# A change to a kernel

A Trainium2 kernel in raw Bass. Each change is traced through the code before it is run; then its result is given, and at the end why.

## The inputs

From the reference program:

~~~python
D_MODEL = 1024
BATCH = 1
SEQ = 512
DEPTH = 1
D_MIX = D_MODEL
HG_HEADS = 4
HG_DK = 128
HG_DV = 128
HG_WIDTH = HG_HEADS * HG_DV
HG_CHUNK = 64
SA_HEADS = 4
SA_HEAD_DIM = 64
SA_WIDTH = SA_HEADS * SA_HEAD_DIM
IDX_HEADS = 8
IDX_DIM = 32
IDX_TOPK_MAX = 256
IDX_TOPK_DIV = 4
Q_BLOCK = 128
CV_WIDTH = D_MIX - HG_WIDTH - SA_WIDTH
CV_WIDTH_FILTER = 31
D_FF = 4 * D_MODEL
N_MOD = 6
EPS = 1e-6
NEG_BIG = -1e30
TINY = 1e-30
IN_SIZES = (
    HG_HEADS * HG_DK,
    HG_HEADS * HG_DK,
    HG_WIDTH,
    HG_WIDTH,
    SA_WIDTH,
    SA_WIDTH,
    SA_WIDTH,
    IDX_HEADS * IDX_DIM,
    IDX_DIM,
    IDX_HEADS,
    2 * CV_WIDTH,
)
D_IN = sum(IN_SIZES)
DEPTH_2 = 2
N_MIXERS = 2
RMS_EPS = 1e-6
LN_EPS = 1e-5
CHUNK = 128
A_WIDTH = 2 * D_MODEL
A_GROUPS = 8
A_GROUP_DIM = A_WIDTH // A_GROUPS
B_WIDTH = 3 * D_MODEL // 2
B_HEADS = 12
B_HEAD_DIM = B_WIDTH // B_HEADS
CONV_WIDTH = 4
RG_C = 8.0
N_A_LAYERS = (DEPTH_2 + 1) // 2
N_B_LAYERS = DEPTH_2 // 2
def setup_inputs(seed=0):
    out = dict(first_inputs(seed))
    for name, value in second_inputs(seed + 1).items():
        if name != "x":
            out[name + "_2"] = value
    return out
def setup_inputs(seed=0):
    import zlib
    import numpy as np
    out = dict(_drawn_inputs(seed))
    spreads = {}
    factors = {'norm_mix_w': 4.0,
     'hg_onorm_w': 6.915,
     'cv_b': 23.832,
     'cv_ln_w': 30.001,
     'cv_ln_b': 64.0,
     'a_ln_w_2': 4.4,
     'a_ln_b_2': 8.0,
     'a_b_s_2': 3.26,
     'b_gate_a_b_2': 62.244,
     'b_gate_x_b_2': 31.39,
     'norm_mlp_w': 6.442}
    for name, (base, spread) in spreads.items():
        noise = np.random.default_rng([zlib.crc32(name.encode()), seed]).standard_normal(out[name].shape)
        drawn = base * np.exp(spread * noise) if base else spread * noise
        out[name] = __import__('jax').numpy.asarray(drawn.astype(out[name].dtype))
    for name, factor in factors.items():
        out[name] = (out[name] * factor).astype(out[name].dtype)
    return out
~~~

## The kernel

This version passes the check below. Parts that the changes do not touch are left out, as marked.

~~~python
from contextlib import ExitStack
import concourse.bass as bass
from concourse import mybir
P = 128
ALU = mybir.AluOpType
ACT = mybir.ActivationFunctionType
F32 = mybir.dt.float32
F32R = mybir.dt.float32r
I32 = mybir.dt.int32
AX_X = mybir.AxisListType.X
TOK = 512
D = 1024
# ... lines 13 to 29 left out
RING = 4
LEAD = 3
# ... lines 32 to 56 left out
STREAM = [t for k in range(KT) for t in (ADA_PE[k], ADA_DVE[k])] + [("w", u) for u in range(LEAD)]
for _u in range(N_IN + KT - LEAD):
    STREAM += [("w", _u + LEAD)] + [ADA_DVE[n] for n in ADA_AT.get(_u, ())]
# ... lines 60 to 63 left out
U_V = U_FF + 64
U_UG = U_V + 16
U_B = U_UG + 48
U_BOUT = U_B + 2 * B_HEADS
U_END = U_BOUT + 16
H_MIX, H_OMIX, H_FF, H_HID, H_SGU, H_Y, H_RG, H_YB = 0, 8, 16, 24, 56, 64, 80, 88
# ... lines 70 to 91 left out
assert all(sum(b in r for rs in ROUNDS_AT.values() for r in rs) == TOPK // 8 for b in (1, 2, 3))
PRODUCTS_AT = {5: 2, 6: 4, 7: 4, 8: 3, 9: 3, 10: 2, 11: 2, 12: 3, 13: 3, 14: 3, 15: 5, 16: 5, 17: 5, 18: 5, 19: 5, 20: 5, 21: 1}
N_PRODUCTS = CVT * (TAPS - 1)
assert sum(PRODUCTS_AT.values()) == N_PRODUCTS
# ... lines 96 to 102 left out
class Chain:
# ... lines 104 to 109 left out
    def wait(self, value=None):
# ... lines 111 to 114 left out
    def loop(self, i, start, steps, first=0):
        self.n = start + (i - first) * steps if first else start + i * steps
def build(nc, a, out):
    with ExitStack() as ctx:
# ... lines 119 to 122 left out
        banks = ctx.enter_context(nc.psum_tensor("banks", [P, 8, TOK], F32))
        xT = sb("xT", [P, KT, TOK])
        h_hi = sb("h_hi", [P, KT, TOK], F32R)
# ... lines 126 to 202 left out
        e0 = sb("e0", [P, 2, TOK], F32, sg)
# ... lines 204 to 207 left out
        e1 = sb("e1", [P, 2, TOK], F32, sg)
        e2 = sb("e2", [P, 2, TOK], F32, sg)
# ... lines 210 to 228 left out
        w_used = sem("w_used")
# ... lines 230 to 232 left out
        h_hi_made = sem("h_hi_made")
        h_ready = sem("h_ready")
# ... lines 235 to 261 left out
        ssq_zero, relu_sq, v_gelu, wsum_made = sem("ssq_zero"), sem("relu_sq"), sem("v_gelu"), sem("wsum_made")
# ... lines 263 to 267 left out
        v_copied, v_aff, v_inner, v_tanh, v_stat = sem("v_copied"), sem("v_aff"), sem("v_inner"), sem("v_tanh"), sem("v_stat")
        v_var, v_root, vh_made, mixed = sem("v_var"), sem("v_root"), sem("vh_made"), sem("mixed")
        u_sq, u_inner, u_tanh, g_sig = sem("u_sq"), sem("u_inner"), sem("u_tanh"), sem("g_sig")
        ug_made, ugp_made, y_out = sem("ug_made"), sem("ugp_made"), sem("y_out")
# ... lines 272 to 283 left out
        def hi_unit(act, u, i=0):
            d = raw_index(u)
            act.wait_ge(raw_in[d % RING], 16 * (d // RING + 1) + 16 * i)
            if u >= RING:
                act.wait_ge(w_used, u - RING + 1 + RING * i)
            src, dst = raw[:, d % RING, :], w_hi[:, u % RING, :]
            if u == 2:
                for s, t in index_parts(src, dst):
                    ins = act.activation(t, s, ACT.Copy)
                ins.then_inc(split_hi, 1)
            else:
                act.activation(dst, src, ACT.Copy).then_inc(split_hi, 1)
        def lo_unit(dve, u, i=0):
            d = raw_index(u)
            dve.wait_ge(split_hi, u + 1 + RING * i)
            src, hi, dst = raw[:, d % RING, :], w_hi[:, u % RING, :].bitcast(F32), w_lo[:, u % RING, :]
            if u == 2:
                for (s, t), (_, h) in zip(index_parts(src, dst), index_parts(src, hi)):
                    ins = dve.tensor_tensor(t, s, h, ALU.subtract)
                ins.then_inc(split_lo, 1)
            else:
                dve.tensor_tensor(dst, src, hi, ALU.subtract).then_inc(split_lo, 1)
# ... lines 306 to 313 left out
        def three(pe, dst, l_hi, l_lo, r_hi, r_lo, first, last):
            pe.matmul(dst, l_hi, r_hi, start=first, stop=False)
# ... lines 316 to 347 left out
        def _(sp):
# ... lines 349 to 385 left out
            def stream(base, count, source, gate_tiles=False):
                with sp.Fori(0, count // RING) as i:
# ... lines 388 to 394 left out
                    for s in range(2 * gate_tiles):
                        sp.wait_ge(g2_used, s + 1 + 2 * i)
                        sp.dma_start(ada2[:, s, :], a["ada_w"][0][bass.ds(i * 2 * P + s * P, P), 5 * D:6 * D])\
# ... lines 398 to 402 left out
            for half in range(2):
                stream(U_FF + 32 * half, 16,
                       lambda i, j: (rows(w1, 0, D)[:, :, bass.ds(i * 4 * P + (16 * half + j) * P, P)], P), half == 0)
                stream(U_FF + 32 * half + 16, 16,
                       lambda i, j: (rows(w2, (16 * half + 8 * (j % 2)) * P, (16 * half + 8 * (j % 2) + 8) * P)
                                     [:, :, bass.ds(i * 2 * P + (j // 2) * P, P)], P))
            wa = a["a_w_in_2"][0]
            stream(U_V, 16, lambda i, j: (rows(wa, 2 * P * j, 2 * P * (j + 1))[:, :, bass.ds(i * 512 + A_WIDTH, 512)], 512))
            wo = a["a_w_out_2"][0]
            for half in range(2):
                stream(U_UG + 24 * half, 16,
                       lambda i, j: (rows(wa, 0, D)[:, :, bass.ds(i * 2 * P + (8 * half + j // 2) * P
                                                                   + 2 * A_WIDTH * (j % 2), P)], P))
                stream(U_UG + 24 * half + 16, 8,
                       lambda i, j: (rows(wo, half * D, (half + 1) * D)[:, :, bass.ds(i * 4 * P + j * P, P)], P))
            wb = a["b_w_in_2"][0]
            stream(U_B, 2 * B_HEADS, lambda i, j: (rows(wb, 0, D)[:, :, bass.ds(i * 2 * P + (j // 2) * P + B_WIDTH * (j % 2), P)], P))
            wbo = a["b_w_out_2"][0]
            stream(U_BOUT, 16, lambda i, j: (rows(wbo, 6 * (j % 2) * P, (6 * (j % 2) + 6) * P)
                                             [:, :, bass.ds(i * 2 * P + (j // 2) * P, P)], P))
# ... lines 423 to 428 left out
        def _(pe):
# ... lines 430 to 460 left out
            def first_units(base, dst, ready, r_hi, r_lo, order=range(KT), between={}):
                for n, k in enumerate(order):
                    pe.wait_ge(h_ready, ready + n + 1)
                    for j, bank in enumerate(dst):
# ... lines 465 to 468 left out
                        if n == KT - 1:
                            last.then_inc(w_used, 1)
# ... lines 471 to 499 left out
            def in_unit(u):
                kind = W_IN_UNITS[u]
                pe.wait_ge(split_lo, u + 1)
                if kind[0] == "fm":
# ... lines 504 to 516 left out
                    for k in range(KT):
                        last = three(pe, banks[:, bank, :], unit(w_hi, u, P)[:, k, :], unit(w_lo, u, P)[:, k, :],
                                     h_hi[:, k, :], h_lo[:, k, :], k == 0, k == KT - 1)
                elif kind[0] == "tm2":
                    for t in range(TT):
                        if kind[2] == 0:
                            pe.wait_ge(evac, E_UNIT[U_HF + t])
                        for kk in range(2):
                            k = 2 * kind[2] + kk
                            last = three(pe, banks[:, HI_BANKS[t], :],
                                         h_hi[:, k, t * P:(t + 1) * P], h_lo[:, k, t * P:(t + 1) * P],
                                         unit(w_hi, u, 512)[:, kk, :], unit(w_lo, u, 512)[:, kk, :],
                                         k == 0, k == KT - 1)
                else:
                    for t in range(TT):
# ... lines 532 to 534 left out
                        for kk in range(4):
                            k = 4 * kind[2] + kk
                            l_hi, l_lo = h_hi[:, k, t * P:(t + 1) * P], h_lo[:, k, t * P:(t + 1) * P]
# ... lines 538 to 541 left out
                last.then_inc(w_used, 1)
# ... lines 543 to 741 left out
            first_units(0, (0, 1, 2), H_MIX, h_hi, h_lo)
# ... lines 743 to 745 left out
            def residual_product(i, base, units, nk, src_hi, src_lo, x0, ready=None, b0=0):
                for j in range(RING):
# ... lines 748 to 752 left out
                    for k in range(nk):
                        kk = (j % units) * nk + k
                        if ready is not None and t == 0:
                            pe.wait_ge(h_ready, ready + kk + 1)
                        last = three(pe, banks[:, b0 + t, :], unit(w_hi, u, P)[:, k, :], unit(w_lo, u, P)[:, k, :],
                                     src_hi[:, kk, :], src_lo[:, kk, :], kk == 0, kk == units * nk - 1)
                    last.then_inc(w_used, 1)
            def residual(base, count, *rest):
                with pe.Fori(0, count // RING) as i:
                    residual_product(i, base, *rest)
            first_units(U_OUT, W_OUT_BANKS[0:3], H_OMIX, h_hi, h_lo, OMIX_ORDER, {1: recurrence_means, 3: recurrence_spread})
            for j in range(3, KT):
# ... lines 765 to 768 left out
                for k in range(KT):
                    last = three(pe, banks[:, W_OUT_BANKS[j], :], unit(w_hi, u, P)[:, k, :], unit(w_lo, u, P)[:, k, :],
                                 h_hi[:, k, :], h_lo[:, k, :], k == 0, k == KT - 1)
                last.then_inc(w_used, 1)
# ... lines 773 to 780 left out
            def ff_unit(half, j, i=0):
# ... lines 782 to 784 left out
                for k in range(KT):
                    last = three(pe, banks[:, j, :], unit(w_hi, u, P)[:, k, :], unit(w_lo, u, P)[:, k, :],
                                 h_hi[:, k, :], h_lo[:, k, :], k == 0, k == KT - 1)
                last.then_inc(w_used, 1)
            for half in range(2):
                pe.wait_ge(x_new, X_FF + KT * half)
                if half == 0:
                    first_units(U_FF, (0, 1, 2), H_FF, h_hi, h_lo)
                    ff_unit(0, 3)
                with pe.Fori(1 - half, 4) as i:
# ... lines 795 to 806 left out
            def v_unit(g, j):
                u, b0 = U_V + 4 * g + j, 4 * (1 - g % 2)
                pe.wait_ge(split_lo, u + 1)
                for kk in range(2):
                    k = 2 * j + kk
                    if g == 0:
                        pe.wait_ge(h_ready, H_SGU + k + 1)
                    for t in range(TT):
                        last = three(pe, banks[:, b0 + t, :],
                                     h_hi[:, k, t * P:(t + 1) * P], h_lo[:, k, t * P:(t + 1) * P],
                                     unit(w_hi, u, 512)[:, kk, :], unit(w_lo, u, 512)[:, kk, :],
                                     k == 0, k == KT - 1)
                last.then_inc(w_used, 1)
# ... lines 820 to 853 left out
            for half in range(2):
                pe.wait_ge(x_new, X_AO + KT * half)
                def half_unit(cc, s, i):
                    u = U_UG + 24 * half + 2 * cc + s
# ... lines 858 to 862 left out
                    last.then_inc(w_used, 1)
                def mix(cc, i):
                    pe.wait_ge(vh_made, 8 * half + cc + 1 + 2 * i)
                    for t in range(TT):
                        last = pe.matmul(banks[:, 4 * (1 - cc) + 2, t * P:(t + 1) * P], vh[:, cc, t, :],
                                         wcT[:, bass.ds(i + 4 * half, 1), :].rearrange("p g t -> p (g t)"),
                                         start=True, stop=True)
                    last.then_inc(mixed, 1)
# ... lines 871 to 879 left out
                with pe.Fori(1 - half, 4) as i:
                    for cc in range(2):
                        pe.wait_ge(h_ready, H_Y + 8 * half + cc - 1 + 2 * i)
# ... lines 883 to 885 left out
                pe.wait_ge(h_ready, H_Y + 8 * half + 7)
                residual(U_UG + 24 * half + 16, KT, 1, KT, h_hi, h_lo, X_AO + KT * half, H_Y + 8 * half, 4)
# ... lines 888 to 890 left out
            def project(j, dst, read, i):
# ... lines 892 to 897 left out
                for k in range(KT):
                    last = three(pe, banks[:, dst, :], unit(w_hi, u, P)[:, k, :], unit(w_lo, u, P)[:, k, :],
                                 h_hi[:, k, :], h_lo[:, k, :], k == 0, k == KT - 1)
                last.then_inc(w_used, 1)
# ... lines 902 to 908 left out
            first_units(U_B, (0, 1, 4), H_RG, h_hi, h_lo)
            pe.wait_ge(split_lo, U_B + 4)
            for k in range(KT):
                last = three(pe, banks[:, 5, :], unit(w_hi, U_B + 3, P)[:, k, :], unit(w_lo, U_B + 3, P)[:, k, :],
                             h_hi[:, k, :], h_lo[:, k, :], k == 0, k == KT - 1)
            last.then_inc(w_used, 1)
            gates(0, 4, 0)
            gates(1, 6, 0)
            with pe.Fori(1, B_HEADS // 2) as i:
# ... lines 918 to 925 left out
            pe.wait_ge(h_ready, H_YB + B_HEADS - 2)
# ... lines 927 to 933 left out
            part(0, 0, 0, 6).then_inc(w_used, 1)
            part(2, 1, 0, 6)
            part(1, 0, 0, 4)
            pe.wait_ge(h_ready, H_YB + B_HEADS)
            part(1, 0, 4, 6).then_inc(w_used, 1)
            pe.wait_ge(split_lo, U_BOUT + 4)
            part(3, 1, 0, 1).then_inc(w_used, 1)
            part(3, 1, 1, 6).then_inc(w_used, 1)
            with pe.Fori(1, 4) as i:
# ... lines 943 to 963 left out
        def _(act):
            chain = Chain(act, s_act)
            def plain_wait():
                act.wait_ge(consts, 1)
# ... lines 968 to 970 left out
            act.activation(c_act[:, :], cT[:, :], ACT.Sigmoid).then_inc(c_sig, 1)
            for m in range(KT):
# ... lines 973 to 975 left out
                act.activation(sqb[:, m % 2, :], banks[:, m % 4, :], ACT.Square).then_inc(sq_made, 1)
                act.activation(xT[:, m, :], banks[:, m % 4, :], ACT.Copy).then_inc(x_new, 1)
# ... lines 978 to 984 left out
            def shifted(n0, shift):
                for k in range(KT):
                    act.wait_ge(h_scaled, n0 + k + 1)
                    if shift is None:
                        act.activation(h_hi[:, k, :], sqb[:, k % 2, :], ACT.Copy).then_inc(h_hi_made, 1)
                    else:
                        act.activation(h_hi[:, k, :], sqb[:, k % 2, :], ACT.Identity,
                                       bias=mod[:, shift + k:shift + k + 1]).then_inc(h_hi_made, 1)
            act.wait_ge(par_turned, 1)
            act.activation(par[:, :], banks[:, 4, 0:P_TILES * P], ACT.Copy).then_inc(par_ready, 1)
# ... lines 995 to 998 left out
            act.activation(row1[0:1, :].rearrange("p (b n) -> p b n", b=2), banks[0:1, 5:7, :], ACT.Copy)\
               .then_inc(rows_read, 1)
            for u in range(LEAD):
                hi_unit(act, u)
            act.wait_ge(mod_ready, 2)
            shifted(0, 0)
            def read_out(u):
# ... lines 1006 to 1009 left out
                act.wait_ge(w_used, u + 1)
                if kind[0] == "tm4":
                    for n, bank in enumerate(SV_BANKS):
                        act.activation(sv[:, 2 * n:2 * n + 2, :].rearrange("p t n -> p (t n)"), banks[:, bank, :], ACT.Copy)\
                           .then_inc(evac, 1)
                    return
                if kind[0] == "tm2":
                    for t, bank in enumerate(HI_BANKS):
                        act.activation(hv[:, t, :], banks[:, bank, :], ACT.Copy).then_inc(evac, 1)
                    return
                out_ = banks[:, UNIT_BANK[u], :]
                if kind[0] == "ikw":
                    act.activation(ikT[0:3 * IDX_D, :], banks[0:3 * IDX_D, UNIT_BANK[u], :], ACT.Copy)
                    act.activation(ikT[3 * IDX_D:, :], banks[0:IDX_D, UNIT_BANK[u], :], ACT.Copy)
                    act.activation(iwT, banks[3 * IDX_D:, UNIT_BANK[u], :], ACT.Copy,
                                   scale=float(IDX_HEADS * IDX_D) ** -0.5).then_inc(evac, 1)
                elif c in (C_IQ, C_IQ + P):
                    act.activation(iqT[:, (c - C_IQ) // P, :], out_, ACT.Copy).then_inc(evac, 1)
                elif c in (C_SQ, C_SQ + P):
                    act.activation(sqT[:, (c - C_SQ) // P, :], out_, ACT.Copy, scale=float(SA_D) ** -0.5).then_inc(evac, 1)
                elif c in (C_SK, C_SK + P):
                    act.activation(skT[:, (c - C_SK) // P, :], out_, ACT.Copy).then_inc(evac, 1)
                elif c >= C_CU:
                    m, gate = (c - C_CU) % CV // P, (c - C_CU) // CV
                    if gate:
                        act.activation(cacc[:, m, :], out_, ACT.Sigmoid).then_inc(evac, 1)
                    else:
                        act.activation(hpad[:, m, TAPS - 1:], out_, ACT.Copy).then_inc(evac, 1)
                elif c < C_HF:
                    h = c // P
                    chain.step(act.activation(hq[:, h, :], out_, ACT.Copy, scale=float(HG_D) ** -0.5))
                    act.activation(hk[:, h, :], out_, ACT.Sigmoid).then_inc(evac, 1)
                elif c < C_HI:
                    h = (c - C_HF) // P
                    act.wait_ge(score_added, 3 * IDX_HEADS)
                    chain.step(act.activation(hf[:, h, :], out_, ACT.Sigmoid))
                    act.wait_ge(q_made, h + 1)
                    act.activation(hk[:, h, :], out_, ACT.Sigmoid, scale=-1.0).then_inc(evac, 1)
                else:
# ... lines 1049 to 1052 left out
                    act.activation(sqb[:, h % 2, :], out_, ACT.Tanh, scale=0.5).then_inc(g_tanh, 1)
# ... lines 1054 to 1062 left out
            def product(n):
# ... lines 1064 to 1070 left out
                act.activation(weighted_tap(n), hpad[:, m, k:k + TOK], ACT.Copy, scale=pcol("cv_w", CVT * k + m))\
# ... lines 1072 to 1079 left out
            def read_turned(b):
# ... lines 1081 to 1083 left out
                if b == 0:
                    act.activation(pT[:, :, 0:P], banks[:, 6, :].rearrange("p (h n) -> p h n", n=P), ACT.Copy)\
                       .then_inc(pt_read, 1)
                elif b == 1:
                    act.activation(pT[:, :, P:3 * P], banks[:, 4:6, :].rearrange("p b (h n) -> p (b h) n", n=2 * P), ACT.Copy)\
                       .then_inc(pt_read, 1)
                else:
                    n = P * (b + 1)
                    act.activation(pT[:, 0:2, 0:n], banks[:, 4:6, 0:n], ACT.Copy)
                    act.activation(pT[:, 2:4, 0:n], banks[:, 6:8, 0:n], ACT.Copy).then_inc(pt_read, 1)
            def read_first_o():
                act.wait_ge(pv_made, 2)
                act.activation(omix[:, 4:6, 0:2 * P].rearrange("p k (b n) -> p k b n", b=2),
                               banks[:, 2, :].rearrange("p (b k n) -> p k b n", b=2, k=2), ACT.Copy).then_inc(ob_made, 2)
            def read_o(b):
                act.wait_ge(pv_made, b + 1)
                act.activation(omix[:, 4:6, b * P:(b + 1) * P],
                               banks[:, 2, 0:2 * P].rearrange("p (k n) -> p k n", n=P), ACT.Copy).then_inc(ob_made, 1)
            def place_near():
                act.wait_ge(far_zero, 1)
                act.wait_ge(lev_read, N_NEAR)
                for r0 in range(0, P, BLOCK):
                    r = slice(r0, r0 + BLOCK)
                    act.activation(hA[r, :, :, r].rearrange("p h c i -> p (h c) i"), near[r, :, :], ACT.Copy)
            def read_level(l):
                b = LEVELS[l - 1]
                act.wait_ge(lev_made, l + 1)
                for j0 in range(0, P, 2 * b):
                    r, c = slice(j0, j0 + b), slice(j0 + b, j0 + 2 * b)
                    ins = act.activation(hA[r, :, :, c].rearrange("p h c i -> p (h c) i"),
                                         banks[r, 4:8, :].rearrange("p h (c i) -> p (h c) i", i=P)[:, :, c], ACT.Copy)
                ins.then_inc(lev_read, 1)
            def read_keys(c):
# ... lines 1117 to 1119 left out
                act.activation(hKT[:, c % 2, :, :], banks[:, (3, 7, 3)[c], :].rearrange("p (h k) -> p h k", h=HG_HEADS), ACT.Copy)\
                   .then_inc(kt_made, 1)
            def square_out(h):
                act.wait_ge(o_made, h + 1)
                act.activation(hq[:, h, :], banks[:, OUT_BANKS[h], :], ACT.Square).then_inc(osq_made, 1)
            def omix_hi(n):
# ... lines 1126 to 1132 left out
                act.activation(h_hi[:, k, :], omix[:, k, :], ACT.Copy).then_inc(h_hi_made, 1)
            def follow(u):
                if u == U_CU:
                    act.wait_ge(iw_turned, 1)
                    act.activation(iw[:, :, :], banks[:, 2, 0:TT * IDX_D].rearrange("p (t n) -> p t n", t=TT)
                                   [:, :, IDX_D - IDX_HEADS:], ACT.Copy).then_inc(iw_made, 1)
# ... lines 1139 to 1144 left out
                if u == U_ATT:
                    for m in range(CVT):
                        act.wait_ge(cen_made, m + 1)
                        act.activation(hpad[:, m, 0:TOK], cacc[:, m, :], ACT.Square).then_inc(csq_made, 1)
# ... lines 1149 to 1162 left out
                if u == U_ATT + 5:
# ... lines 1164 to 1168 left out
                    hi_unit(act, U_OUT + LEAD)
# ... lines 1170 to 1172 left out
            def lead(u):
# ... lines 1174 to 1178 left out
                if u == U_ATT + 4:
                    for m in range(CVT):
                        act.wait_ge(cn_made, m + 1)
                        chain.link(act.activation(hpad[:, m, 0:TOK], cacc[:, m, :], ACT.Tanh, bias=clb[:, m:m + 1], scale=0.5))
# ... lines 1183 to 1187 left out
            for u in range(N_IN):
                hi_unit(act, u + LEAD)
# ... lines 1190 to 1202 left out
            def residual(base, count, units, x0, q0=None, leads=True, scaled=False):
                def turn(i, lead):
                    for j in range(RING):
                        if lead or j + LEAD < RING:
                            hi_unit(act, base + j + LEAD, i)
                        if (j + 1) % units == 0 and q0 is not None:
# ... lines 1209 to 1211 left out
                            x = xT[:, bass.ds(i * per + t, 1), :].rearrange("p a n -> p (a n)")
                            plain_wait()
                            act.activation(sqb[:, t % 2, :], x, ACT.Square).then_inc(sq_made, 1)
                            if scaled:
                                w = par[:, bass.ds(i * per + (PCOL["final_norm_w"] + t), 1)]
                                act.wait_ge(sq2_added, t + 1 + per * i)
                                plain_wait()
                                act.activation(relu[:, t % 2, :], x, ACT.Square, scale=w).then_inc(sq1_made, 1)
                                plain_wait()
                                act.activation(h_hi[:, bass.ds(i * per + t, 1), :].rearrange("p a n -> p (a n)"), x, ACT.Copy,
                                               scale=scale4[:, bass.ds(i * per + t, 1)]).then_inc(h_hi_made, 1)
                if leads:
                    with act.Fori(0, count // RING) as i:
                        turn(i, True)
                else:
                    with act.Fori(0, count // RING - 1) as i:
                        turn(i, True)
                    turn(count // RING - 1, False)
            for j in range(KT):
                if j:
                    hi_unit(act, U_OUT + j + LEAD)
                act.wait_ge(x_new, X_OUT + j + 1)
                act.wait_ge(sq_added, Q_OUT + j - 1)
                act.activation(sqb[:, j % 2, :], xT[:, j, :], ACT.Square).then_inc(sq_made, 1)
# ... lines 1236 to 1240 left out
            for half in range(2):
                with act.Fori(0, 4) as i:
                    for j in range(RING):
                        u = U_FF + 32 * half + j
                        n = 16 * half + j
                        hi_unit(act, u + LEAD, i)
                        act.wait_ge(w_used, u + 1 + RING * i)
                        act.wait_ge(h_ready, H_HID + n - 1 + RING * i)
                        act.activation(relu[:, j % 2, :], banks[:, j, :], ACT.Relu).then_inc(evac, 1)
                        act.wait_ge(evac, E_FF + n + 1 + RING * i)
                        plain_wait()
                        act.activation(hid_hi[:, bass.ds(i * RING + j, 1), :].rearrange("p a n -> p (a n)"),
                                       relu[:, j % 2, :], ACT.Square).then_inc(h_hi_made, 1)
                if half == 1:
                    act.wait_ge(ws_turned, 1)
                    act.activation(wcT[:, :, :].rearrange("p (b g) t -> p b (g t)", b=2), banks[:, 4:6, :], ACT.Copy)\
# ... lines 1257 to 1259 left out
                chain.link(act.activation(junk[:, :], eps_c[:, 0:1], ACT.Sqrt))
                act.wait_ge(mean2_made, 1)
                act.activation(rs1[:, :], banks[:, 3, 0:TT], ACT.Sqrt, bias=eps_c[:, 0:1]).then_inc(root_made, 1)
                act.activation(rs[:, :], rs[:, :], ACT.Sqrt, bias=eps_c[:, 2:3]).then_inc(root_made, 1)
            def v_spread():
                act.wait_ge(spread_made, 3)
                act.activation(rstd[:, :], banks[:, 0, :], ACT.Copy).then_inc(spread_read, 1)
                act.activation(e2[:, 0, :], banks[:, 1, :], ACT.Copy).then_inc(spread_read, 1)
            for g in range(4):
                for j in range(4):
                    hi_unit(act, U_V + 4 * g + j + LEAD)
                    if g == 0 and j == 0:
                        v_roots()
                    if g == 0 and j == 2:
                        v_spread()
                for k in V_NORMS[g]:
                    act.wait_ge(h_scaled, S_SGU + k + 1)
                    act.activation(n_hi[:, k, :], sqb[:, k % 2, :], ACT.Copy).then_inc(n_hi_made, 1)
                act.wait_ge(w_used, U_V + 4 * g + 4)
                for t in range(TT + 1):
                    n, bank = 4 * g + t, 4 * (1 - g % 2) + t
                    if t < TT:
                        act.activation(vt[:, t, 512 * g:512 * (g + 1)], banks[:, bank, :], ACT.Copy, scale=rs[:, t:t + 1])\
                           .then_inc(v_copied, 1)
                        act.wait_ge(v_stat, V0 + n - 1)
                        act.activation(e0[:, t % 2, :], banks[:, bank, :], ACT.Square, scale=rs[:, t:t + 1]).then_inc(evac, 1)
# ... lines 1286 to 1310 stand in the diff
            act.wait_ge(sp_abs, 1)
            act.activation(spt[:, 1, :], spt[:, 0, :], ACT.Exp, scale=-1.0).then_inc(sp_exp, 1)
            act.wait_ge(pad_zero, 1)
            act.wait_ge(sp_ready, 1)
            def read_x(cc, i):
                act.wait_ge(w_used, U_B + 2 * cc + 1 + RING * i)
                act.activation(xbp[:, cc, B_TAPS:], banks[:, 4 * cc, :], ACT.Copy).then_inc(evac, 1)
            def read_gates(cc, i):
                act.wait_ge(gates_made, cc + 1 + 2 * i)
                plain_wait()
                act.activation(t_r[:, cc, :], banks[:, 4 * cc + 2, :], ACT.Sigmoid,
                               bias=par[:, bass.ds(i * 2 + (PCOL["b_gate_a_b_2"] + cc), 1)]).then_inc(evac, 1)
                plain_wait()
                act.activation(t_i[:, cc, :], banks[:, 4 * cc + 3, :], ACT.Sigmoid,
                               bias=par[:, bass.ds(i * 2 + (PCOL["b_gate_x_b_2"] + cc), 1)]).then_inc(evac, 1)
            def read_g(cc, i):
                act.wait_ge(w_used, U_B + 2 * cc + 2 + RING * i)
                act.activation(t_sg[:, cc, :], banks[:, 4 * cc + 1, :], ACT.Sigmoid).then_inc(g_sig, 1)
            def decay_curves(i):
                for cc in range(2):
                    act.wait_ge(evac, E_RG + (4, 6)[cc] + 6 * i)
                    plain_wait()
                    act.activation(t_a[:, cc, :], t_r[:, cc, :], ACT.Exp,
                                   scale=spt[:, 1, bass.ds(i * 2 + cc, 1)]).then_inc(ra_made, 1)
                for cc in range(2):
                    act.wait_ge(ra_made, cc + 1 + 2 * i)
                    plain_wait()
                    act.activation(t_r[:, cc, :], t_r[:, cc, :], ACT.Tanh,
                                   scale=spt[:, 4, bass.ds(i * 2 + cc, 1)]).then_inc(rt_made, 1)
# ... lines 1340 to 1342 left out
            def yb_high(cc, i):
                act.wait_ge(yb_out, cc + 1 + 2 * i)
                plain_wait()
                act.activation(yb_hi[:, bass.ds(i * 2 + cc, 1), :].rearrange("p a n -> p (a n)"), t_b[:, cc, :],
                               ACT.Copy).then_inc(h_hi_made, 1)
            def turn(i, before):
                hi_unit(act, U_B + LEAD, i)
# ... lines 1350 to 1352 left out
                hi_unit(act, U_B + 1 + LEAD, i)
                hi_unit(act, U_B + 2 + LEAD, i)
# ... lines 1355 to 1360 left out
                hi_unit(act, U_B + 3 + LEAD, i)
# ... lines 1362 to 1364 left out
            with act.Fori(1, B_HEADS // 2) as i:
# ... lines 1366 to 1374 left out
            for t in range(TT):
                act.wait_ge(fin_turned, 1)
                act.activation(y_tok[:, t, 0:512], banks[:, 2 + t, :], ACT.Copy, scale=rs[:, t:t + 1]).then_inc(y_made, 1)
        @block.vector
        def _(dve):
# ... lines 1380 to 1427 left out
            def normalised(n, r0, scale, shift):
# ... lines 1429 to 1434 left out
                def low(k):
                    dve.wait_ge(h_hi_made, r0 + k + 1)
                    t, hi = sqb[:, k % 2, :], h_hi[:, k, :].bitcast(F32)
# ... lines 1438 to 1442 left out
                    ins.then_inc(h_ready, 1)
                if shift is not None:
                    dve.wait_ge(mod_ready, 2 if n == 1 else 5)
                for k in range(KT):
                    if k >= 2:
                        dve.wait_ge(h_ready, r0 + k - 1)
# ... lines 1449 to 1452 left out
                    if n == 1 and k < LEAD:
                        lo_unit(dve, k)
# ... lines 1455 to 1589 left out
            def omix_lo(n):
                k = OMIX_ORDER[n]
                dve.wait_ge(h_hi_made, H_OMIX + n + 1)
                dve.tensor_tensor(h_lo[:, k, :], omix[:, k, :], h_hi[:, k, :].bitcast(F32), ALU.subtract).then_inc(h_ready, 1)
# ... lines 1594 to 1598 left out
            def slot(u):
                lo_unit(dve, u + LEAD)
# ... lines 1601 to 1653 left out
            lo_unit(dve, U_OUT + LEAD)
# ... lines 1655 to 1665 left out
            def residual(base, count, units, x0, q0=None, gate=None, leads=True, scaled=False, last=False, b0=0):
                per = RING // units
                def turn(i, lead):
                    for j in range(RING):
                        if lead or j + LEAD < RING:
                            lo_unit(dve, base + j + LEAD, i)
                        if (j + 1) % units == 0:
                            t = j // units
                            dve.wait_ge(w_used, base + j + 1 + RING * i)
                            x = xT[:, bass.ds(i * per + t, 1), :].rearrange("p a n -> p (a n)")
                            if gate is None:
                                ins = dve.tensor_tensor(x, x, banks[:, b0 + t, :], ALU.add)
                            else:
                                ins = dve.scalar_tensor_tensor(x, banks[:, b0 + t, :], mod[:, bass.ds(i * per + (gate + t), 1)],
# ... lines 1680 to 1685 left out
                            if last:
                                w = par[:, bass.ds(i * per + (PCOL["norm_f_w_2"] + t), 1)]
                                dve.wait_ge(x_new, x0 + t + 1 + per * i)
                                dve.tensor_scalar(x, x, w, None, ALU.mult).then_inc(fin_scaled, 1)
                            if scaled:
# ... lines 1691 to 1694 left out
                                k = bass.ds(i * per + t, 1)
                                dve.wait_ge(h_hi_made, H_SGU + t + 1 + per * i)
                                dve.scalar_tensor_tensor(h_lo[:, k, :].rearrange("p a n -> p (a n)"), x, scale4[:, k],
                                                         h_hi[:, k, :].rearrange("p a n -> p (a n)").bitcast(F32),
                                                         ALU.mult, ALU.subtract).then_inc(h_ready, 1)
                if leads:
                    with dve.Fori(0, count // RING) as i:
                        turn(i, True)
                else:
                    with dve.Fori(0, count // RING - 1) as i:
# ... lines 1705 to 1707 left out
            for j in range(KT):
                if j:
                    lo_unit(dve, U_OUT + j + LEAD)
                for n in ADA_AT.get(N_IN + j, ()):
                    ada_tile(n)
                dve.wait_ge(w_used, U_OUT + j + 1)
# ... lines 1714 to 1728 left out
            for half in range(2):
                with dve.Fori(0, 4) as i:
                    for j in range(RING):
                        n = 16 * half + j
                        lo_unit(dve, U_FF + 32 * half + j + LEAD, i)
                        dve.wait_ge(evac, E_FF + n + 1 + RING * i)
                        dve.wait_ge(h_ready, H_HID + n - 1 + RING * i)
                        dve.tensor_tensor(relu2[:, j % 2, :], relu[:, j % 2, :], relu[:, j % 2, :], ALU.mult)\
                           .then_inc(relu_sq, 1)
                        if half == 0 and j % 2:
# ... lines 1739 to 1741 left out
                            dve.scalar_tensor_tensor(acc2[:, :], ada2[:, s, :], c_act[:, bass.ds(i * 2 + s, 1)], acc2[:, :],
                                                     ALU.mult, ALU.add).then_inc(g2_used, 1)
                        dve.wait_ge(relu_sq, n + 1 + RING * i)
                        dve.wait_ge(h_hi_made, H_HID + n + 1 + RING * i)
                        dve.tensor_tensor(hid_lo[:, bass.ds(i * RING + j, 1), :].rearrange("p a n -> p (a n)"),
                                          relu2[:, j % 2, :],
                                          hid_hi[:, bass.ds(i * RING + j, 1), :].rearrange("p a n -> p (a n)").bitcast(F32),
                                          ALU.subtract).then_inc(h_ready, 1)
# ... lines 1750 to 1771 left out
            def v_norms(ks):
# ... lines 1773 to 1777 left out
                for k in ks:
# ... lines 1779 to 1785 left out
                    dve.scalar_tensor_tensor(xT[:, k, :], xT[:, k, :], pcol("final_norm_w", k), e2[:, 0, :], ALU.mult, ALU.mult)\
                       .then_inc(x_new, 1)
                low(ks[-1])
            for g in range(4):
                for j in range(4):
                    lo_unit(dve, U_V + 4 * g + j + LEAD)
                    if g == 0 and j == 0:
                        v_roots()
                    if g == 0 and j == 1:
                        mask_sums()
                if V_NORMS[g]:
                    v_norms(V_NORMS[g])
                for t in range(TT + 1):
                    if t < TT:
                        n = 4 * g + t
                        e, v = e0[:, t % 2, :], vt[:, t, 512 * g:512 * (g + 1)]
                        dve.wait_ge(evac, E_V + n + 1)
                        dve.wait_ge(v_copied, n + 1)
                        dve.tensor_scalar(e, e, GELU_C * GELU_A, GELU_C, ALU.mult, ALU.add).then_inc(v_aff, 1)
                        dve.wait_ge(v_aff, n + 1)
                        dve.tensor_tensor(e, e, v, ALU.mult).then_inc(v_inner, 1)
                    if t:
                        n = 4 * g + t - 1
                        e, v = e0[:, (t - 1) % 2, :], vt[:, t - 1, 512 * g:512 * (g + 1)]
                        dve.wait_ge(v_tanh, n + 1)
                        dve.scalar_tensor_tensor(v, e, 1.0, v, ALU.add, ALU.mult).then_inc(v_gelu, 1)
                        dve.wait_ge(v_gelu, n + 1)
                        dve.bn_stats(vst[:, t - 1, g, :], v).then_inc(v_stat, 1)
# ... lines 1814 to 1819 stand in the diff
                for t in range(TT):
                    ins = dve.tensor_scalar(vh[:, cc, t, :], vt[:, t, bass.ds(i * 2 * P + c * P, P)],
                                            vmv[:, t, 0:1], vrs[:, t:t + 1], ALU.subtract, ALU.mult)
                ins.then_inc(vh_made, 1)
# ... lines 1824 to 1833 stand in the diff
                    dve.wait_ge(u_aff, c + 1 + 2 * i)
                    dve.tensor_tensor(e, e, banks[:, 4 * (1 - cc), :], ALU.mult).then_inc(u_inner, 1)
                    dve.scalar_tensor_tensor(eb[:, cc, :], wsum[:, bass.ds(i + 4 * half, 1), :].rearrange("p g t -> p (g t)"),
                                             par[:, bass.ds(i * 2 + (PCOL["a_ln_b_2"] + c), 1)],
                                             bsp[:, bass.ds(i + 4 * half, 1), :].rearrange("p g t -> p (g t)"),
                                             ALU.mult, ALU.add).then_inc(eb_made, 1)
                    lo_unit(dve, u + 1 + LEAD, i)
                    dve.wait_ge(u_tanh, c + 1 + 2 * i)
                    dve.scalar_tensor_tensor(e, e, 1.0, banks[:, 4 * (1 - cc), :], ALU.add, ALU.mult).then_inc(u_gelu, 1)
                    dve.wait_ge(g_sig, c + 1 + 2 * i)
                    dve.tensor_tensor(e1[:, cc, :], e1[:, cc, :], banks[:, 4 * (1 - cc) + 1, :], ALU.mult).then_inc(ug_made, 1)
                    dve.wait_ge(mixed, c + 1 + 2 * i)
                    dve.wait_ge(eb_made, c + 1 + 2 * i)
                    dve.scalar_tensor_tensor(e2[:, cc, :].rearrange("p (n t) -> p n t", t=P),
                                             banks[:, 4 * (1 - cc) + 2, :].rearrange("p (n t) -> p n t", t=P),
                                             lnw2[:, bass.ds(i * 2 + c, 1)],
                                             eb[:, cc, :].unsqueeze(1).broadcast_to([P, TT, P]),
                                             ALU.mult, ALU.add).then_inc(s_mixed, 1)
                    dve.wait_ge(s_mixed, c + 1 + 2 * i)
                    dve.wait_ge(ugp_made, c + 1 + 2 * i)
                    dve.tensor_tensor(e2[:, cc, :], e2[:, cc, :], e, ALU.mult).then_inc(y_out, 1)
                    dve.wait_ge(y_out, c + 1 + 2 * i)
                    dve.wait_ge(h_hi_made, H_Y + c + 1 + 2 * i)
                    k = bass.ds(i * 2 + cc, 1)
# ... lines 1858 to 1871 stand in the diff
            dve.wait_ge(x_new, X_BO)
            chain.link(dve.tensor_scalar(m_, lam, -1.0, 0.0, ALU.mult, ALU.max))
            chain.link(dve.tensor_scalar(s_, lam, 0.0, None, ALU.max))
            dve.tensor_tensor(s_, s_, m_, ALU.add).then_inc(sp_abs, 1)
            normalised(5, H_RG, lambda k: pcol("norm_w_2", KT + k), None)
            new_sum(5)
            dve.memset(xbp[:, :, 0:B_TAPS], 0.0).then_inc(pad_zero, 1)
            dve.wait_ge(sp_exp, 1)
            chain.link(dve.tensor_scalar(s_, e_, 2.0, None, ALU.add))
            chain.link(dve.reciprocal(s_, s_))
            chain.link(dve.tensor_tensor(s_, s_, e_, ALU.mult))
            chain.link(dve.tensor_tensor(q_, s_, s_, ALU.mult))
            chain.link(dve.tensor_scalar(o_, q_, 1.0 / 17, None, ALU.mult))
            for k in (15, 13, 11, 9, 7, 5, 3):
                chain.link(dve.scalar_tensor_tensor(o_, o_, 1.0 / k, q_, ALU.add, ALU.mult))
            chain.link(dve.scalar_tensor_tensor(o_, o_, 1.0, s_, ALU.add, ALU.mult))
            chain.link(dve.scalar_tensor_tensor(o_, o_, 2.0, m_, ALU.mult, ALU.add))
            chain.link(dve.tensor_scalar(e_, o_, -RG_C, None, ALU.mult))
            dve.tensor_scalar(o_, o_, RG_C / 2, None, ALU.mult).then_inc(sp_ready, 1)
            def conv(cc, i, first=False):
                dve.wait_ge(evac, E_RG + cc + 1 + 6 * i)
                if not first:
                    dve.wait_ge(gates_made, cc - 1 + 2 * i)
                    dve.wait_ge(ix_made, cc - 1 + 2 * i)
                for k in range(B_TAPS):
                    src = xbp[:, cc, 1 + k:1 + k + TOK]
                    w = par[:, bass.ds(i * 2 + (PCOL["b_conv_w_2"] + B_HEADS * k + cc), 1)]
                    if k == 0:
                        ins = dve.tensor_scalar(xc[:, cc, :], src, w, par[:, bass.ds(i * 2 + (PCOL["b_conv_b_2"] + cc), 1)],
# ... lines 1901 to 1926 left out
            def gated(cc, i):
                dve.wait_ge(evac, E_RG + (4, 6)[cc] + 6 * i)
                dve.tensor_tensor(t_i[:, cc, :], t_i[:, cc, :], xc[:, cc, :], ALU.mult).then_inc(ix_made, 1)
                dve.wait_ge(g_sig, 2 * KT + cc + 1 + 2 * i)
                dve.tensor_tensor(t_g[:, cc, :], t_sg[:, cc, :], banks[:, 4 * cc + 1, :], ALU.mult).then_inc(gg_made, 1)
            def yb_low(cc, i):
                dve.wait_ge(h_hi_made, H_YB + cc + 1 + 2 * i)
                k = bass.ds(i * 2 + cc, 1)
                dve.tensor_tensor(yb_lo[:, k, :].rearrange("p a n -> p (a n)"), t_b[:, cc, :],
                                  yb_hi[:, k, :].rearrange("p a n -> p (a n)").bitcast(F32),
                                  ALU.subtract).then_inc(h_ready, 1)
            def turn(i, before):
                lo_unit(dve, U_B + LEAD, i)
# ... lines 1940 to 1942 left out
                lo_unit(dve, U_B + 1 + LEAD, i)
                lo_unit(dve, U_B + 2 + LEAD, i)
# ... lines 1945 to 1950 left out
                lo_unit(dve, U_B + 3 + LEAD, i)
                gated(1, i)
            turn(0, None)
            with dve.Fori(1, B_HEADS // 2) as i:
# ... lines 1955 to 1968 left out
        def _(pool):
# ... lines 1970 to 2053 left out
            for half in range(2):
                with pool.Fori(0, 4) as i:
                    for cc in range(2):
# ... lines 2057 to 2059 left out
                        pool.tensor_tensor(e0[:, cc, :], e0[:, cc, :], e1[:, cc, :], ALU.mult).then_inc(ugp_made, 1)
            pool.wait_ge(x_new, X_BO)
            def load_gates(cc, i):
                for n, name in enumerate(("b_gate_a_w_2", "b_gate_x_w_2")):
                    w = a[name][0][bass.ds(i * 2 + cc, 1), :, :].rearrange("h i j -> (h i) j")
# ... lines 2065 to 2067 left out
            with pool.Fori(0, B_HEADS // 2 - 1) as i:
# ... lines 2069 to 2090 left out
~~~

## The check

Each version is built for the chip and then run in the instruction-level simulator with its race detector on. The run must end, and the outputs must be finite and agree with the reference within bounds. A version can fail by a data race, a semaphore race, a deadlock, NaN or inf, wrong values, a read of memory that it has not written, or a refusal by the build. The simulator fills memory that was never written with NaN and refuses most reads of bytes that still belong to an earlier tile.

## Change 1, to the kernel above

~~~diff
--- before.py
+++ after.py
@@ -1286,25 +1286,36 @@
                     if t:
                         act.wait_ge(v_inner, n)
                         act.activation(e0[:, (t - 1) % 2, :], e0[:, (t - 1) % 2, :], ACT.Tanh).then_inc(v_tanh, 1)
+            def u_square(cc, i, half):
+                c = 8 * half + cc
+                act.wait_ge(w_used, U_UG + 24 * half + 2 * cc + 1 + RING * i)
+                act.wait_ge(h_ready, H_Y + c - 1 + 2 * i)
+                act.activation(e0[:, cc, :], banks[:, 4 * (1 - cc), :], ACT.Square).then_inc(u_sq, 1)
+            hi_unit(act, U_UG + LEAD)
+            u_square(0, 0, 0)
             act.wait_ge(v_var, TT)
             act.activation(vrs[:, :], vmv[:, :, 1], ACT.Sqrt, bias=eps_c[:, 1:2]).then_inc(v_root, 1)
             for half in range(2):
-                with act.Fori(0, 4) as i:
+                def chunk(cc, i, first=False):
+                    u, c = U_UG + 24 * half + 2 * cc, 8 * half + cc
+                    if not first:
+                        hi_unit(act, u + LEAD, i)
+                        u_square(cc, i, half)
+                    act.wait_ge(u_inner, c + 1 + 2 * i)
+                    act.activation(e0[:, cc, :], e0[:, cc, :], ACT.Tanh).then_inc(u_tanh, 1)
+                    hi_unit(act, u + 1 + LEAD, i)
+                    act.wait_ge(w_used, u + 2 + RING * i)
+                    act.activation(e1[:, cc, :], banks[:, 4 * (1 - cc) + 1, :], ACT.Sigmoid).then_inc(g_sig, 1)
+                    act.wait_ge(y_out, c + 1 + 2 * i)
+                    plain_wait()
+                    act.activation(h_hi[:, bass.ds(i * 2 + cc, 1), :].rearrange("p a n -> p (a n)"), e2[:, cc, :],
+                                   ACT.Copy).then_inc(h_hi_made, 1)
+                if half == 0:
+                    chunk(0, 0, True)
+                    chunk(1, 0)
+                with act.Fori(1 - half, 4) as i:
                     for cc in range(2):
-                        u, c = U_UG + 24 * half + 2 * cc, 8 * half + cc
-                        hi_unit(act, u + LEAD, i)
-                        act.wait_ge(w_used, u + 1 + RING * i)
-                        act.wait_ge(h_ready, H_Y + c - 1 + 2 * i)
-                        act.activation(e0[:, cc, :], banks[:, 4 * (1 - cc), :], ACT.Square).then_inc(u_sq, 1)
-                        act.wait_ge(u_inner, c + 1 + 2 * i)
-                        act.activation(e0[:, cc, :], e0[:, cc, :], ACT.Tanh).then_inc(u_tanh, 1)
-                        hi_unit(act, u + 1 + LEAD, i)
-                        act.wait_ge(w_used, u + 2 + RING * i)
-                        act.activation(e1[:, cc, :], banks[:, 4 * (1 - cc) + 1, :], ACT.Sigmoid).then_inc(g_sig, 1)
-                        act.wait_ge(y_out, c + 1 + 2 * i)
-                        plain_wait()
-                        act.activation(h_hi[:, bass.ds(i * 2 + cc, 1), :].rearrange("p a n -> p (a n)"), e2[:, cc, :],
-                                       ACT.Copy).then_inc(h_hi_made, 1)
+                        chunk(cc, i)
                 residual(U_UG + 24 * half + 16, KT, 1, X_AO + KT * half, Q_AO if half else None)
             root(5)
             shifted(S_RG, None)
@@ -1814,6 +1825,7 @@
             dve.wait_ge(v_stat, V0 + 16)
             for t in range(TT):
                 dve.bn_aggr(vmv[:, t, :], vst[:, t, :, :].rearrange("p a n -> p (a n)")).then_inc(v_var, 1)
+            lo_unit(dve, U_UG + LEAD)
             dve.wait_ge(v_root, 1)
             chain.link(dve.reciprocal(vrs[:, :], vrs[:, :]))
             def values(cc, c, i):
@@ -1824,10 +1836,14 @@
             values(0, 0, 0)
             values(1, 1, 0)
             for half in range(2):
-                def chunk(cc, i, ahead):
+                def chunk(cc, i, first, ahead):
                     u, c = U_UG + 24 * half + 2 * cc, 8 * half + cc
                     dve.wait_ge(h_ready, H_Y + c - 1 + 2 * i)
-                    lo_unit(dve, u + LEAD, i)
+                    if not first:
+                        lo_unit(dve, u + LEAD, i)
+                        if ahead:
+                            dve.wait_ge(mixed, c + 2 * i)
+                            values(1 - cc, c + 1, i)
                     e = e0[:, cc, :]
                     dve.wait_ge(u_sq, c + 1 + 2 * i)
                     dve.tensor_scalar(e, e, GELU_C * GELU_A, GELU_C, ALU.mult, ALU.add).then_inc(u_aff, 1)
@@ -1858,14 +1874,15 @@
                     dve.tensor_tensor(h_lo[:, k, :].rearrange("p a n -> p (a n)"), e2[:, cc, :],
                                       h_hi[:, k, :].rearrange("p a n -> p (a n)").bitcast(F32),
                                       ALU.subtract).then_inc(h_ready, 1)
-                    if ahead:
-                        values(cc, c + 2, i)
-                with dve.Fori(0, 4 - half) as i:
+                if half == 0:
+                    chunk(0, 0, True, True)
+                    chunk(1, 0, False, True)
+                with dve.Fori(1 - half, 4 - half) as i:
                     for cc in range(2):
-                        chunk(cc, i, True)
+                        chunk(cc, i, False, True)
                 if half == 1:
-                    for cc in range(2):
-                        chunk(cc, 3, False)
+                    chunk(0, 3, False, True)
+                    chunk(1, 3, False, False)
                 residual(U_UG + 24 * half + 16, KT, 1, X_AO + KT * half, Q_AO if half else None, b0=4)
             lam = pcol("b_lambda_2", 0, B_HEADS)
             s_, e_, m_, q_, o_ = (spt[:, k, :] for k in range(5))
~~~

### Trace

1. The diff, in order.
 - ACT: `u_square` is split out. `hi_unit(act, U_UG + LEAD)` and `u_square(0, 0, 0)` move ahead of `act.wait_ge(v_var, TT)`. This touches `w_hi`, `e0[:, 0]`, bank 4, `split_hi` and `u_sq`.
 - ACT: the chunk body becomes a function. Half 0 peels chunks 0 and 1, and the loop becomes `Fori(1 - half, 4)`.
 - DVE: `lo_unit(dve, U_UG + LEAD)` moves between `bn_aggr` and the wait on `v_root`.
 - DVE: `values` moves from the chunk's end to near its start, as `values(1 - cc, c + 1, i)` behind `mixed >= c + 2i`. This touches `vh`, `vt` and `vh_made`.
 - DVE: half 0 peels two chunks, and the last two chunks of half 1 change flags.

2. Values schedule. The prologue fills chunk 0 in `vh[:,0]` and chunk 1 in `vh[:,1]`.
 - Chunk(0,0,True) makes nothing.
 - Chunk(1,0): c=1, `mixed >= 1`, `values(0, 2, 0)` makes chunk 2 in slot 0.
 - i=1, cc=0: `mixed >= 2`, `values(1, 1, 1)` reads `vt` at 256+128=384, which is chunk 3.
 - Half 0, i=3, cc=1: `values(0, 2, 3)` starts at 768+256=1024, chunk 8.
 - Half 1, i=0, cc=0: c=8, `mixed >= 8`, chunk 9.
 - Last, i=3, cc=0: `values(1, 9, 3)` starts at 768+1152=1920, chunk 15, ending at 2048. The final chunk makes none.
 Each of the 16 is made once, so `vh_made` ends at 16 as `mix` expects.

3. Does a new `vh` write overtake PE's read? Making chunk m+1 overwrites the slot that the mix of m-1 read. The wait demands `mixed >= m`, so mixes 0..m-1 have completed. The increment sits on the last matmul, and the Trainium skill's TensorE page says matmuls complete in program order. This is ordered.

4. Can the later `values` deadlock? Chunk m makes m+1 near its start, and `mix` of m needs `vh_made >= m+1`, whose m-th entry was made in chunk m-1. Chunk m's new wait `mixed >= m` was already met inside chunk m-1 by `dve.wait_ge(mixed, c + 1 + 2 * i)`. For half 1, chunk 8 is made before the half 0 residual, and chunk 9 inside chunk 8. No cycle in the printed lines.

5. Weight ring order. ACT's hoisted `hi_unit(U_UG+3)` needs `w_used >= U_UG`, so all V units are done. Its index follows g=3, j=3, which handled U_UG+2. DVE's `lo_unit(U_UG+3)` follows its own U_UG+2 likewise. Both peeled first chunks skip exactly that unit, then take U_UG+4 through `u + 1 + LEAD`. Chunk 1 takes U_UG+5 and U_UG+6. The loop at i=1 starts at U_UG+3+4=U_UG+7. The split order is whole.

6. Can the early `u_square` block `v_root`? It needs `w_used >= U_UG + 1` and `h_ready >= H_Y - 1 = 63`. Units U_UG to U_UG+2 are split at g=3, and U_UG+3 is split by DVE before its wait on `v_root`. PE needs `vh` only for `mix`. PE's half 0 opening is left out (lines 871 to 879), and nothing printed shows it waiting on `vh_made` before U_UG's increment. No cycle is shown.

7. Bank 4 at the early square. V group 3 has b0 = 4*(1-1) = 0, using banks 0 to 3, and group 2 used 4 to 7. Chunk 0's u is in bank 4, read after its unit's `w_used`. The read is ordered after PE's write.

8. `e0[:, 0]`, which the early square writes. Who used it last? In group 3, t=2 gives n=14 in slot 0 and t=3 gives n=15 in slot 1. DVE's last read of slot 0 is at t=3, `dve.scalar_tensor_tensor(v, e, 1.0, v, ALU.add, ALU.mult).then_inc(v_gelu, 1)` with n=14. It is followed by `bn_stats`, raising `v_stat` to V0+15. Removing the square from behind `act.wait_ge(v_var, TT)` removes the old cover: `v_var` comes after `dve.wait_ge(v_stat, V0 + 16)`.

9. Which ACT waits remain before that write?
 - At t=3, `act.wait_ge(v_stat, V0 + n - 1)` with n=15 asks V0+14, which covers only n=13.
 - At t=4, ACT waits `v_inner >= 16` before the last tanh. On DVE at t=3 the product for n=15 giving `v_inner` 16 is issued before the n=14 gelu, so it proves nothing about that gelu.
 - `v_tanh` goes from ACT to DVE and orders the tanh before the read, not the read before a later write.
 - `hi_unit(U_UG+3)` waits on a DMA and on `w_used >= U_UG`, both tied to earlier work.

10. Could PE carry the order? `w_used >= U_UG + 1` needs `split_lo` through about U_UG+3 in the first units. DVE produces U_UG to U_UG+2 at the top of g=3, ahead of its t loop. U_UG+3 on DVE does follow all V gelus and `bn_aggr`. If PE's first three-unit group waits only for its own three units, as `first_units` with three banks does in its other calls, it does not reach U_UG+3. Bank frees through `evac` for n=12 to 15 are ACT squares and copies, which precede the gelus. `h_ready >= 63` is from the residual ahead of the SGU stage, produced before DVE's g=0 runs. None of these includes `v_gelu` 15. Lines 871 to 879 could hold another wait, but none is shown.

11. Is this a real overlap? ACT may finish the n=15 tanh, copy U_UG+3 and square into `e0[:, 0]` with no edge from DVE's n=14 read. Usual timing may separate them, but the Trainium skill's overview says engines run in parallel unless a semaphore stands between. It is a write after read with nothing ordering the pair. If it struck, `vt` for n=14 would also be wrong.

12. Remaining places. The peeled ACT chunks use integer i in `bass.ds(i * 2 + cc, 1)`, giving 0 and 1. `u_square(1, 0, 0)` on slot 1 comes after ACT's `y_out >= 1`, which DVE raises after all V work, so it is covered. `vrs` is untouched until `v_var >= TT`. Operands and memories are as before.

13. Weighing: indices, counts and rings hold. The fault met first is the early `u_square(0, 0, 0)` writing `e0[:, 0]` against DVE's n=14 gelu read, now ordered by no printed wait. The race detector should report it. The reservation is PE's unprinted opening.

Verdict before the run: it fails with a data race (chance of passing: 17 in 100).

### Result

The version failed with a data race.

~~~text
RaceCondition: Single-core race (core 0)
WRITE(e0) without proper synchronization with prior op READ(e0) which is DVE instruction #693, but this WRITE is only synchronized with DVE instructions through #692.
Prior Instruction I-8066 : DVE TensorScalarPtr wait:S[v_tanh]>=15 out=[dt.float32@vt_set+5632:[[8192, 128], [1, 512]]] in=[dt.float32@e0_set:[[1024, 128], [1, 512]], 1, dt.float32@vt_set+5632:[[8192, 128], [1, 512]]] op0=AluOpType.add reverse0=False op1=AluOpType.mult reverse1=False apply_transpose=False is_tensor_scalar_addr=False is_scalar_tensor_tensor=True is_tensor_tensor_scan=False negate_second_output=False  update:S[v_gelu]++1
Current Instruction I-5948 : ACT Activation wait:S[h_ready]>=63 out=[dt.float32@e0_set:[[1024, 128], [1, 512]]] in=[dt.float32@banks_set+2048:[[4096, 128], [1, 512]], 0, 1, 0] func=ActivationFunctionType.Square  update:S[u_sq]++1
~~~

## Trying a fix

Step 8 found this fault. Its unprotected read is DVE #693, I-8066, the n=14 gelu waiting for `v_tanh` 15; its write is ACT I-5948, behind `h_ready` 63. A repair must make the hoisted square wait for `v_gelu` 15; slot 1 is already covered by `y_out`.

~~~diff
--- before.py
+++ after.py
@@ -1293,4 +1293,5 @@
                 act.activation(e0[:, cc, :], banks[:, 4 * (1 - cc), :], ACT.Square).then_inc(u_sq, 1)
             hi_unit(act, U_UG + LEAD)
+            act.wait_ge(v_gelu, 15)
             u_square(0, 0, 0)
             act.wait_ge(v_var, TT)
~~~

The fifteenth `v_gelu` increment belongs to the n=14 gelu, so its read of `e0[:, 0]` ends before the square. That gelu needs only `v_tanh` 15 and the earlier n=15 copy and square, all issued by ACT before the new wait, so no cycle arises. The sixteenth increment follows DVE's own wait for fifteen, so the count is ordered. What remains is a hidden fault in the moved `values` or in PE's left-out opening. Chance of passing: 88 in 100.

The patched version passed the check.

The run confirms that the wait orders the pair and that no second fault shows; the patched version was not run on a chip. The patch cures the fault and gives up only the overlap of the square with DVE's work up to that gelu. "Must" is too strong: `v_stat` V0+15 in the same place would do. "Needs only" omits `dve.wait_ge(v_aff, n + 1)` for n=15, which DVE raises itself.

## Why change 1 failed

The rule is that a buffer may be rewritten only after a semaphore covers its last reader on another engine. Before the change the square stood after `act.wait_ge(v_var, TT)`, and DVE raised `v_var` behind `dve.wait_ge(v_stat, V0 + 16)`, which covered that read. The Trainium skill's overview says engines run in parallel unless a semaphore orders them, so a chip could be harmed: the gelu would read squared values.

The trace in hindsight. Steps 8 and 9 decided it, and they hold: they name the slot's last reader and show that none of the waits listed in step 9 covers it. Step 6 rested on left-out lines of PE's half 0 opening, and step 10 on a guess about its first-unit grouping ("about U_UG+3"). The result settles the doubt in step 10: no unseen wait carried the gelu's completion to the square. Read as a unit, "about U_UG+3" was therefore false: DVE splits that unit after all the V gelus, so a wait for it would have ordered the square. Read as a count of `split_lo`, it stands for units up to U_UG+2 only, which fits the report. The patched version, which differs by one wait, also bears out in the simulator the findings of steps 2 to 6 on `vh`, `mixed`, the ring and the absence of a deadlock.

To carry over. When an instruction that overwrites a shared scratch slot is hoisted above a wait, find that slot's last reader on the other engine and check that a remaining wait counts that reader or something ordered after it, not an instruction issued just before it.
